# A change to a kernel

A Trainium2 kernel in raw Bass. Each change is traced through the code before it is run; then its result is given, and at the end why.

## The inputs

From the reference program:

~~~python
D_MODEL = 1024
BATCH = 1
SEQ = 1024
DEPTH = 1
CHUNK = 64
POOL_WIDTH = D_MODEL // 2
POOL_WINDOWS = (2, 4, 8, 16)
N_POOL_GROUPS = len(POOL_WINDOWS)
POOL_GROUP = POOL_WIDTH // N_POOL_GROUPS
ATTN_WIDTH = D_MODEL - POOL_WIDTH
HEAD_DIM = 64
N_HEADS = ATTN_WIDTH // HEAD_DIM
Q_BLOCK = 128
IN_WIDTH = POOL_WIDTH + 3 * ATTN_WIDTH + N_HEADS
N_EXPERTS = 32
TOP_K = 4
D_EXPERT = D_MODEL
SWIGLU_LIMIT = 7.0
SWIGLU_ALPHA = 1.702
EXPERT_BLOCK = 128
RMS_EPS = 1e-5
kernel_name = 'hybrid_pool_fox_moe_block'
_drawn_inputs = setup_inputs
def setup_inputs(seed: int = 0) -> dict:
    key = jax.random.key(seed)
    ks = jax.random.split(key, 16)
    f32 = jnp.float32
    L = DEPTH
    def nrm(k, shape, scale):
        return jax.random.normal(k, shape, f32) * scale
    return {
        'x': nrm(ks[0], (BATCH, SEQ, D_MODEL), 1.0),
        'g_mix': 1.0 + nrm(ks[1], (L, D_MODEL), 0.05),
        'w_in': nrm(ks[2], (L, D_MODEL, IN_WIDTH), D_MODEL ** -0.5),
        'b_forget': 2.0 + nrm(ks[3], (L, N_HEADS), 0.5),
        'w_pool': nrm(ks[4], (L, N_POOL_GROUPS, POOL_GROUP, POOL_GROUP), POOL_GROUP ** -0.5),
        'pool_scale': 1.0 + nrm(ks[5], (L, POOL_WIDTH), 0.1),
        'w_out': nrm(ks[6], (L, D_MODEL, D_MODEL), D_MODEL ** -0.5),
        'g_ffn': 1.0 + nrm(ks[7], (L, D_MODEL), 0.05),
        'w_router': nrm(ks[8], (L, D_MODEL, N_EXPERTS), D_MODEL ** -0.5),
        'b_router': nrm(ks[9], (L, N_EXPERTS), 0.01),
        'w_up': nrm(ks[10], (L, N_EXPERTS, D_MODEL, 2 * D_EXPERT), D_MODEL ** -0.5),
        'b_up': nrm(ks[11], (L, N_EXPERTS, 2 * D_EXPERT), 0.01),
        'w_down': nrm(ks[12], (L, N_EXPERTS, D_EXPERT, D_MODEL), D_EXPERT ** -0.5),
        'b_down': nrm(ks[13], (L, N_EXPERTS, D_MODEL), 0.01),
        'g_final': 1.0 + nrm(ks[14], (D_MODEL,), 0.05),
    }
def setup_inputs(seed=0):
    import zlib
    import numpy as np
    out = dict(_drawn_inputs(seed))
    spreads = {}
    factors = {'b_up': 8.0, 'b_down': 8.0}
    for name, (base, spread) in spreads.items():
        noise = np.random.default_rng([zlib.crc32(name.encode()), seed]).standard_normal(out[name].shape)
        drawn = base * np.exp(spread * noise) if base else spread * noise
        out[name] = __import__('jax').numpy.asarray(drawn.astype(out[name].dtype))
    for name, factor in factors.items():
        out[name] = (out[name] * factor).astype(out[name].dtype)
    return out
~~~

## The kernel

This version passes the check below. Parts that the changes do not touch are left out, as marked.

~~~python
from contextlib import ExitStack, nullcontext
import numpy as np
import concourse.bass as bass
from concourse import mybir
F32 = mybir.dt.float32
F32R = mybir.dt.float32r
BF16 = mybir.dt.bfloat16
I32 = mybir.dt.int32
U32 = mybir.dt.uint32
ALU = mybir.AluOpType
ACT = mybir.ActivationFunctionType
AX = mybir.AxisListType
P = 128
D = 1024
S = 1024
KT = D // P
NT = S // P
PW = 512
NG = 4
PAD = 16
AW = 512
HD = 64
NH = AW // HD
# ... lines 24 to 29 left out
CW = 512
NCH = 6
# ... lines 32 to 40 left out
U_PIECES = KT - NATIVE
AHEAD = 2
PIECES = U_PIECES + 4
SLOT = (0, 2, 1, 3, 0, 4, 1, 2, 0, 3, 1, 4)
class Map:
    def __init__(self, nc, at, end):
        self.nc, self.at, self.end = nc, at, end
    def take(self, name, shape, dt, at=None):
        size = 1
        for n in shape[1:]:
            size *= n
        size *= 2 if dt == BF16 else 4
        off = self.at if at is None else at
        if at is None:
            self.at += (size + 31) // 32 * 32
            assert self.at <= self.end, (name, self.at, self.end)
        return self.nc.alloc_sbuf_tensor_at(name, shape, dt, offset=off)
def build(nc, x, g_mix, w_in, b_forget, w_pool, pool_scale, w_out, g_ffn, w_router, b_router,
          w_up, b_up, w_down, b_down, g_final, ident_in, out):
    ctx = ExitStack()
    with ctx:
        def sem(name):
            return ctx.enter_context(nc.semaphore(name))
# ... lines 64 to 72 left out
        raw_at = keep.at
        raw = [keep.take(f"weights{i}", [P, KT, CW], F32) for i in range(NCH)]
        raw_r = [keep.take(f"weights{i}_r", [P, KT, CW], F32R, at=raw_at + 4 * KT * CW * i) for i in range(NCH)]
        yp_hi = keep.take("y_pool_hi", [P, 4, S], F32R, at=raw_at + 4 * KT * CW * 2)
        ya_hi = keep.take("y_attn_hi", [P, 4, S], F32R, at=raw_at + 4 * KT * CW * 3)
        h_rest = keep.take("h_t_rest", [P, KT, S], F32R, at=raw_at + 4 * KT * CW * 4)
        ident = keep.take("ident", [P, P], F32)
# ... lines 80 to 86 left out
        ps = ctx.enter_context(nc.psum_tensor("ps", [P, 8 * 512], F32))
        psum = [ps[:, i * 512:(i + 1) * 512] for i in range(8)]
# ... lines 89 to 115 left out
        QS = [m.take(f"q_stack{i}", [P, S], F32R) for i in range(2)]
        KS = [m.take(f"k_stack{i}", [P, S], F32R) for i in range(2)]
        maskb = m.take("mask", [P, P], BF16)
        s_on = sem("attn_consts")
# ... lines 120 to 133 left out
        u_at = m.at
# ... lines 135 to 137 left out
        pout = [m.take(f"pool_out{i}", [P, S], F32) for i in range(2)]
# ... lines 139 to 142 left out
        QK_ROWS = HD + 2
        QA = [m.take(f"q_and_ones{i}", [P, S], F32R, at=u_at + 4 * S * i) for i in range(2)]
        KA = [m.take(f"k_rest_and_neg_c{i}", [P, S], F32R, at=u_at + 4 * S * (2 + i)) for i in range(2)]
        VH = [m.take(f"v_head{i}", [P, NT, HD], F32, at=pout_at + 4 * NT * HD * i) for i in range(2)]
        wp = m.take("w_pool_sb", [P, NG, P], F32)
        wf = m.take("w_f", [P, KT, NH], F32)
        wf_r = m.take("w_f_rounded_and_rest", [P, KT, 32 + NH], F32R)
        psc = m.take("pool_scale_col", [P, NG], F32)
        bfc = m.take("b_forget_col", [NH, 1], F32)
# ... lines 152 to 157 left out
        N_V, N_U, N_Q, GRP = 0, NT, NT + 8, NT + 24
# ... lines 159 to 171 left out
        s_wf = sem("w_f_split")
        s_wi = [sem(f"w_in_landed{i}") for i in range(4)]
        s_wo = [sem(f"w_out_landed{i}") for i in range(2)]
        W_SLOT, HI_SLOT = (0, 2, 0, 2), (1, 3, 1, 3)
        s_g = sem("proj_group")
        s_ge = [sem("proj_even_evacuated"), sem("proj_odd_evacuated")]
        s_st = [sem(f"proj_stored{i}") for i in range(4)]
        s_qh = sem("qk_rounded")
# ... lines 180 to 186 stand in the diff
        s_fa = sem("forget_act")
        s_fx = sem("neg_log_f_done")
        s_nc = sem("neg_c_stored")
        s_rc = sem("rcount_set")
        s_uv = sem("pool_dve")
        s_pm = sem("pool_product")
        s_pe = sem("pool_evacuated")
        s_ps = [sem(f"pool_stored{i}") for i in range(2)]
# ... lines 195 to 197 left out
        count = 4
        for g in range(NG):
            count += (g + 1) + 3
            POOL_DONE.append(count)
        def quarter(t, q):
            return t[:, 2 * q:2 * q + 2, :]
        def load_qk(sp, h, s):
            q = bass.ds(h * HD, HD)
            for part in range(2):
                sp.dma_start(QS[s][part * HD:(part + 1) * HD].bitcast(F32), qk_d[0, part, q]).then_inc(s_ld[s], 16)
            for part in range(2):
                sp.dma_start(KS[s][part * HD:(part + 1) * HD].bitcast(F32), qk_d[1, 0, q]).then_inc(s_ld[s], 16)
            sp.dma_start(QA[s][0:HD].bitcast(F32), qk_d[0, 0, q]).then_inc(s_ld[s], 16)
            sp.dma_start(KA[s][0:HD].bitcast(F32), qk_d[1, 1, q]).then_inc(s_ld[s], 16)
            sp.dma_start(KA[s][HD:QK_ROWS].bitcast(F32), negc_d[bass.ds(h, 1)].rearrange("h a s -> (h a) s")).then_inc(s_ld[s], 16)
        def load_v(eng, h, s):
            q = bass.ds(h * HD, HD)
            eng.dma_start(VH[s][:], v_d[:, q].rearrange("(k p) d -> p k d", p=P)).then_inc(s_lv[s], 16)
        with nc.Block() as block:
            def w_round(act, c, q):
# ... lines 218 to 221 left out
                act.activation(quarter(raw_r[HI_SLOT[c]], q), quarter(raw[W_SLOT[c]], q), ACT.Copy).then_inc(s_va, 1)
            def w_rest(dve, c, q):
                dve.wait_ge(s_va, 4 * c + q + 1)
                dve.tensor_tensor(quarter(raw_r[W_SLOT[c]], q), quarter(raw[W_SLOT[c]], q),
                                  quarter(raw_r[HI_SLOT[c]], q).bitcast(F32), ALU.subtract).then_inc(s_vb, 1)
            def h_round(act, i):
                for b in range(2):
                    act.wait_ge(s_tr, 2 * i + b + 1)
                    act.activation(hT_r[:, 4 * b:4 * b + 4, i * P:(i + 1) * P],
                                   psum[4 + b][:].rearrange("p (k t) -> p k t", k=4), ACT.Copy).then_inc(s_hh, 1)
            def h_take_rest(dve, i):
                for b in range(2):
                    dve.wait_ge(s_hh, 2 * i + b + 1)
                    k, tok = slice(4 * b, 4 * b + 4), slice(i * P, (i + 1) * P)
                    dve.tensor_tensor(h_rest[:, k, tok], psum[4 + b][:].rearrange("p (k t) -> p k t", k=4),
                                      hT_r[:, k, tok].bitcast(F32), ALU.subtract).then_inc(s_hl, 1)
            def stored_before(slot):
                k = slot // 4
                return 16 * min(k, 2) + 32 * max(k - 2, 0)
            def store(sp, n):
                if n < N_U:
                    sp.wait_ge(s_ge[n % 2], n // 2 + 1)
                    sp.dma_start(v_d[n * P:(n + 1) * P, :], stage[n % 4][:]).then_inc(s_st[n % 4], 16)
# ... lines 245 to 248 left out
                sp.dma_start(qk_d[ft // 4, 0, rows, cols], stage_hi[n % 4][:].bitcast(F32)).then_inc(s_st[n % 4], 16)
                sp.wait_ge(s_ql, n - N_Q + 1)
                sp.dma_start(qk_d[ft // 4, 1, rows, cols], stage_lo[n % 4][:].bitcast(F32)).then_inc(s_st[n % 4], 16)
            @block.sync
            def _(sp):
                sp.dma_start(grow[0:1, :], g_mix).then_inc(s_c, 16)
                sp.dma_start(xt[0][:], x_rows[0:P, :]).then_inc(s_x[0], 16)
                sp.dma_start(ident[:], ident_in).then_inc(s_id, 16)
                sp.dma_start(xt[1][:], x_rows[P:2 * P, :]).then_inc(s_x[1], 16)
                for i in range(2, NT):
# ... lines 259 to 262 left out
                    if i == 3:
                        sp.dma_start(raw[W_SLOT[1]][:], pro_chunks[1]).then_inc(s_wi[1], 16)
                sp.dma_start(wf[:], cols(w_in0, PW + 3 * AW, NH)).then_inc(s_c2, 16)
# ... lines 266 to 272 left out
                sp.dma_start(raw[W_SLOT[2]][:], pro_chunks[2]).then_inc(s_wi[2], 16)
                sp.wait_ge(s_g, N_Q)
                sp.dma_start(raw[W_SLOT[3]][:], pro_chunks[3]).then_inc(s_wi[3], 16)
                for n in range(N_Q, GRP):
                    store(sp, n)
                    if n == N_Q + 12:
                        for slot in range(2):
                            sp.wait_ge(s_st[slot], stored_before(N_Q + slot + 4))
                        sp.wait_ge(s_on, 4)
# ... lines 282 to 286 left out
            def _(pool):
# ... lines 288 to 294 left out
                pool.memset(maskb[:], 0.0).then_inc(s_on, 1)
                pool.wait_ge(s_on, 1)
                pool.affine_select(out=maskb[:], in_=maskb[:], pattern=[[-1, P]], compare_op=ALU.is_ge,
                                   fill=NEG, base=0, channel_multiplier=1).then_inc(s_on, 1)
# ... lines 299 to 301 left out
                for s in range(2):
                    pool.wait_ge(s_on, 2 + s)
                    pool.memset(QA[s][HD:QK_ROWS].bitcast(F32), 1.0).then_inc(s_on, 1)
                pool.wait_ge(s_ps[0], 16 * NG // 2)
                pool.wait_ge(s_ps[1], 16 * NG // 2)
                for slot in range(4):
                    pool.wait_ge(s_st[slot], stored_before(8))
                for head in range(2):
                    load_v(pool, head, head)
            def evac(eng, n):
                eng.wait_ge(s_g, n + 1)
                if N_U <= n < N_Q:
                    g, half = divmod(n - N_U, 2)
                    if g >= 2:
                        eng.wait_ge(s_uv, POOL_DONE[g - 2])
                    dst = ubuf[g % 2][:, PAD + half * 512:PAD + half * 512 + 512]
                else:
                    if n >= 4:
                        eng.wait_ge(s_st[n % 4], stored_before(n))
                    dst = stage[n % 4][:]
                if n % 2 == 0:
                    eng.activation(dst, psum[n % 4][:], ACT.Copy).then_inc(s_ge[0], 1)
                else:
                    eng.tensor_copy(dst, psum[n % 4][:]).then_inc(s_ge[1], 1)
            def qk_scale(n):
                return HD ** -0.5 if n < N_Q + 8 else 1.0
            def qk_round(act, n):
                act.wait_ge(s_g, n + 1)
                act.wait_ge(s_st[n % 4], stored_before(n - 8))
# ... lines 331 to 336 left out
            def _(act):
# ... lines 338 to 404 left out
            def _(dve):
# ... lines 406 to 453 left out
                for g in range(NG):
# ... lines 455 to 460 left out
                    src, w = u, 1
                    for lev in range(g + 1):
                        dst = usum[lev % 2]
# ... lines 464 to 470 left out
                        src, w = dst, 2 * w
                    other = usum[(g + 1) % 2]
                    dve.wait_ge(s_uv, cnt)
                    dve.scalar_tensor_tensor(out=other[:, PAD:], in0=src[:, PAD:], scalar=1.0 / w,
                                             in1=u[:, PAD:], op0=ALU.mult, op1=ALU.subtract).then_inc(s_uv, 1)
                    cnt += 1
                    dve.wait_ge(s_uv, cnt)
                    dve.tensor_tensor(src[:, PAD:PAD + w - 1], src[:, PAD:PAD + w - 1], rc[:, 0:w - 1], ALU.mult).then_inc(s_uv, 1)
                    cnt += 1
                    dve.wait_ge(s_uv, cnt)
                    dve.tensor_tensor(other[:, PAD:PAD + w - 1], src[:, PAD:PAD + w - 1],
                                      u[:, PAD:PAD + w - 1], ALU.subtract).then_inc(s_uv, 1)
# ... lines 483 to 487 left out
                for n in range(N_Q, GRP):
# ... lines 489 to 494 left out
                    if n == N_Q + 8:
                        dve.wait_ge(s_nh, 1)
                        dve.tensor_tensor(ncl[:], negc[:], nch[:].bitcast(F32), ALU.subtract).then_inc(s_nl, 1)
            @block.tensor
            def _(pe):
# ... lines 500 to 562 left out
                def split_product(o, w, w_rest, half):
                    tok = slice(half * 512, half * 512 + 512)
# ... lines 565 to 570 left out
                for half in range(2):
                    pe.wait_ge(s_hl, 8 * half + 8)
                    tok = slice(half * 512, half * 512 + 512)
                    for k in range(KT):
                        pe.matmul(psum[6 + half][0:32 + NH, :], wf_r[:, k, :], hT_r[:, k, tok], start=(k == 0), stop=False)
                        last = pe.matmul(psum[6 + half][0:32 + NH, :], wf_r[:, k, :], h_rest[:, k, tok], start=False,
                                         stop=(k == KT - 1))
                    last.then_inc(s_f, 1)
                for n in range(N_U, GRP):
# ... lines 580 to 583 left out
                    w, rest, f = raw_r[HI_SLOT[c]], raw_r[W_SLOT[c]], slice(t * P, (t + 1) * P)
                    split_product(psum[n % 4][:], lambda k: w[:, k, f], lambda k: rest[:, k, f], half).then_inc(s_g, 1)
                    if half == 1 and n >= N_U + 5 and (n - N_U - 5) // 2 < NG:
                        pool_product((n - N_U - 5) // 2)
        m = phase()
        m.end = attn_end
        ya_at = m.at
        ya_lo = m.take("y_attn_lo", [P, 4, S], F32R)
        mix_at = m.at
        prb = [m.take(f"prob_big{i}", [P, S], F32) for i in range(2)]
# ... lines 594 to 601 stand in the diff
        rrs = m.take("row_sum_inv", [P, 16], F32)
        assert m.at <= pout_at
        m.at = pout_at + 4 * NT * HD * 2
# ... lines 605 to 635 stand in the diff
            return (pts if n % 2 else ptb)[n // 2 % 2]
        def logits_at(n):
            return psum[4] if n % 2 else psum2[n // 2 % 2]
        def banks_until(n):
            return 3 * (n // 2) + (3 if n % 2 else 2)
# ... lines 641 to 845 stand in the diff
        msk = m2.take("chosen", [P, NT, NE], BF16)
        ios = m2.take("iota_slot", [P, SLOTS], BF16)
        tok2 = m2.take("token_id", [P, NT, 2], BF16)
        m2 = Map(nc, mix_end + 4 * (4 * S + D), late_at)
        tri = m2.take("tri", [P, P], BF16)
        onb = m2.take("ones_b", [P, P], BF16)
        trif = m2.take("tri_f", [P, P], F32)
# ... lines 853 to 923 left out
        part = m.take("last_part", [NE, ITEMS], F32)
# ... lines 925 to 930 left out
        m.at, m.end = moe_at, late_at
# ... lines 932 to 957 left out
        m.at = yp_at
# ... lines 959 to 974 left out
        m.at = yp_at + 4 * 4 * S
# ... lines 976 to 980 left out
        BLK = (P, SLOTS - P)
# ... lines 982 to 1019 left out
        with nc.Block() as block:
            def class_ends(eng):
                return [eng.value_load(nit[0:1, c:c + 1], min_val=c + 2, max_val=MAX_ITEMS) for c in range(NCLS)]
            def last_item(eng):
                return eng.value_load(nit[0:1, NCLS:NCLS + 1], min_val=NCLS - 1, max_val=MAX_ITEMS)
            def by_width(eng, ends, narrow, item):
                last_narrow = eng.value_load(nit[0:1, NCLS + 1:], min_val=1, max_val=MAX_ITEMS)
                with eng.Fori(0, last_narrow) as i:
                    narrow(i, 1)
                with eng.Fori(last_narrow, ends[0]) as i:
                    narrow(i, 2)
                for w, first, last in zip(WIDTHS[1:], ends, ends[1:]):
                    with eng.Fori(first, last) as i:
                        item(i, w, 2)
            def before_last(eng, i, w, n_items):
                return eng.If(i + 1 < n_items) if w == WIDTHS[-1] else nullcontext()
            def x_evac(eng, i, parity, blocks=2):
                for r in range(parity, 4, 2):
                    eng.wait_ge(s_xt, 4 * i + r + 1)
                    for b in range(blocks):
                        dst = xg[:, 2 * r:2 * r + 2, b * P:b * P + BLK[b]]
                        src = psum[4 + r][:, 2 * b * P:2 * (b + 1) * P].rearrange("p (k t) -> p k t", k=2)[:, :, 0:BLK[b]]
                        if parity == 0:
                            last = eng.activation(dst, src, ACT.Copy)
                        else:
                            last = eng.tensor_copy(dst, src)
                    last.then_inc(s_xe[parity], 1)
            @block.sync
            def _(sp):
                for i in range(NT):
# ... lines 1050 to 1055 stand in the diff
                        for r in range(2):
                            sp.dma_start(bst[r * NE:(r + 1) * NE, :], b_up[0]).then_inc(s_dl, 16)
                            sp.dma_start(bst[(r + 2) * NE:(r + 3) * NE, 0:D], b_down[0]).then_inc(s_dl, 16)
                sp.wait_ge(s_ex, 3)
                sp.dma_start(h2g_d.rearrange("(i p) r -> p i r", p=P)[:, :, D:ROW], gall[:]).then_inc(s_gs, 16)
                sp.wait_ge(s_tb, 1)
                e0 = sp.value_load(tab[0:1, 0:1], min_val=0, max_val=NE - 1)
                for c in range(NCH):
# ... lines 1064 to 1067 left out
                    sp.dma_start(rows_of(raw[c], 2 if c < 4 else 4), narrow_chunk(e0, c)).then_inc(s_raw[c], 16)
                def next_chunks(i, narrow):
                    e = sp.value_load(tab[0:1, bass.ds(i + 1, 1)], min_val=0, max_val=NE - 1)
                    for c in range(NCH):
                        sp.wait_ge(s_pd, i * NCH + (c + 1))
                        if narrow:
                            sp.dma_start(rows_of(raw[c], 2 if c < 4 else 4), narrow_chunk(e, c)).then_inc(s_raw[c], 16)
                        else:
                            sp.dma_start(raw[c][:], item_chunk(e, c)).then_inc(s_raw[c], 16)
                with sp.Fori(0, last_narrow) as i:
                    next_chunks(i, True)
                with sp.Fori(last_narrow, n_items - 1) as i:
# ... lines 1080 to 1087 left out
                sp.dma_start(gfin[:], g_final.unsqueeze(0).to_broadcast([P, D])).then_inc(s_gf, 16)
# ... lines 1089 to 1092 left out
            def _(pool):
# ... lines 1094 to 1137 left out
                pool.sem_inc(s_sd, 1)
# ... lines 1139 to 1151 left out
                with pool.Fori(0, n_items - 1) as i:
# ... lines 1153 to 1161 left out
                    pool.sem_inc(s_sd, 1)
# ... lines 1163 to 1177 left out
            def _(act):
# ... lines 1179 to 1185 left out
                def h2_t(i, b):
# ... lines 1187 to 1189 left out
                    act.activation(h2t[i % 2][:, 4 * b:4 * b + 4, :], psum[4 + b][:].rearrange("p (k t) -> p k t", k=4),
                                   ACT.Copy).then_inc(s_te, 1)
                def h2_rows(i):
                    act.wait_ge(s_xi, i + 1)
                    act.activation(h2r[i % 4][:], h2r[i % 4][:], ACT.Copy, scale=rst2[:, i:i + 1]).then_inc(s_h2, 1)
# ... lines 1195 to 1256 left out
                def round_piece(i, j):
                    c, src = piece_of(raw, j)
# ... lines 1259 to 1363 left out
            def _(dve):
                step = [0]
                def done(ins):
# ... lines 1367 to 1423 left out
                count, over, rest = sm[:, 0:1], sm[:, 1:2], sm[:, 2:3]
# ... lines 1425 to 1529 left out
                def evac(i, w, c, e):
# ... lines 1531 to 1544 left out
                    dve.scalar_tensor_tensor(out=tm[:, :, 0:w], in0=ln_[:, :, 0:w], scalar=1.0 - LIMIT, in1=gl[:, :, 0:w],
                                             op0=ALU.max, op1=ALU.mult).then_inc(s_tm, 1)
                    dve.wait_ge(s_tm, 2 * i + part + 1)
                    dve.wait_ge(s_sg, 2 * i + part + 1)
                    dve.tensor_tensor(hid[:, 4 * part:4 * part + 4, 0:w], tm[:, :, 0:w], sg[:, :, 0:w],
                                      ALU.mult).then_inc(s_hf, 1)
                def gate_in(i):
# ... lines 1552 to 1555 left out
                    dve.tensor_copy(gn[:, 0:1], rows[0][:, bass.ds(e + D, 1)]).then_inc(s_gn, 2)
                def x_rest(i):
                    dve.wait_ge(s_xe[0], 2 * i + 1)
                    dve.tensor_tensor(xl[:, 0:4 - NATIVE, :], psum[4][:, NATIVE * P:].rearrange("p (k t) -> p k t", k=4 - NATIVE),
                                      xh[:, 0:4 - NATIVE, :].bitcast(F32), ALU.subtract).then_inc(s_xe[1], 1)
                    dve.wait_ge(s_xe[0], 2 * i + 2)
                    dve.tensor_tensor(xl[:, 4 - NATIVE:, :], psum[5][:].rearrange("p (k t) -> p k t", k=4),
                                      xh[:, 4 - NATIVE:, :].bitcast(F32), ALU.subtract).then_inc(s_xe[1], 1)
                def piece_rest(i, j):
# ... lines 1565 to 1568 left out
                    ins = dve.tensor_tensor(piece_of(raw_r, j)[1], piece_of(raw, j)[1], wh[SLOT[j]][:].bitcast(F32), ALU.subtract)
# ... lines 1570 to 1576 left out
                def hidden_rows(i, part):
                    dve.wait_ge(s_evd, 4 * i + 2 * part + 2)
                    dve.wait_ge(s_sg, 2 * i + part + 1)
                    dve.scalar_tensor_tensor(out=hdr[part][:], in0=psum[part][:], scalar=LIMIT, in1=lnr[:],
                                             op0=ALU.min, op1=ALU.mult).then_inc(s_tm, 1)
                    dve.wait_ge(s_tm, 2 * i + part + 1)
                    dve.scalar_tensor_tensor(out=hdr[part][:], in0=sgr[:], scalar=s7[:], in1=hdr[part][:],
                                             op0=ALU.min, op1=ALU.mult).then_inc(s_hf, 1)
                def hidden_t_rest(i, part):
                    dve.wait_ge(s_uh, 2 * i + part + 1)
                    h = slice(4 * part, 4 * part + 4)
                    dve.tensor_tensor(ul[:, h, :], psum[6 + part][:].rearrange("p (k t) -> p k t", k=4),
                                      uh[:, h, :].bitcast(F32), ALU.subtract).then_inc(s_ul, 1)
# ... lines 1590 to 1633 left out
                dve.tensor_copy(gn[:, 0:1], rows[0][:, bass.ds(e + D, 1)]).then_inc(s_gn, 1)
# ... lines 1635 to 1639 left out
                def item(i, w, blocks):
# ... lines 1641 to 1644 left out
                    dve.tensor_copy(selx[:], pme[:, bass.ds(e, 1)].to_broadcast([P, P])).then_inc(s_bs, 2)
# ... lines 1646 to 1667 left out
                def scaled_rows(dst, src, j):
                    dve.wait_ge(s_fa2, 2 * j + 2)
                    dve.reciprocal(fs[:, 2 * NT + 4 + j:2 * NT + 5 + j], fs[:, NT + 2 + j:NT + 3 + j]).then_inc(s_fo, 1)
                    dve.wait_ge(s_fo, 2 * j + 1)
                    dve.scalar_tensor_tensor(out=dst, in0=src, scalar=fs[:, 2 * NT + 4 + j:2 * NT + 5 + j],
                                             in1=gfin[:], op0=ALU.mult, op1=ALU.mult).then_inc(s_fo, 1)
# ... lines 1674 to 1679 left out
                dve.wait_ge(s_yx, 1)
                dve.tensor_tensor(yr[1][0:BLK[1], :], yr[1][0:BLK[1], :], arow[1][0:BLK[1], :], ALU.add).then_inc(s_fy, 1)
                for half in range(2):
                    dve.wait_ge(s_pd, last * NCH + (half + 5))
                    h = slice(half * 512, half * 512 + 512)
                    dve.scalar_tensor_tensor(out=yr[0][:, h], in0=psum[2 * half][:], scalar=gc[:, 0:1], in1=arow[0][:, h],
                                             op0=ALU.mult, op1=ALU.add).then_inc(s_fy, 1)
                for b in (1, 0):
# ... lines 1688 to 1694 stand in the diff
                        pe.wait_ge(s_ol, 3 * NH // 2)
                    if i >= 2:
                        pe.wait_ge(s_x2, 2 * (i - 2) + half + 1)
                    o = psum[2 * (i % 2) + half][:]
                    for k in range(KT):
                        hi = yp_hi[:, k, tok] if k < 4 else ya_hi[:, k - 4, tok]
                        lo = yp_lo[:, k, tok] if k < 4 else ya_lo[:, k - 4, tok]
                        pe.matmul(o, hi, raw_r[half][:, k, :], start=(k == 0), stop=False)
                        pe.matmul(o, hi, raw_r[4 + half][:, k, :], start=False, stop=False)
                        last = pe.matmul(o, lo, raw_r[half][:, k, :], start=False, stop=(k == KT - 1))
                        between(k)
                    last.then_inc(s_og, 1)
                def h2_transpose(i, k):
# ... lines 1708 to 1712 left out
                    last = pe.transpose(psum[4 + b][:, j * P:(j + 1) * P], h2r[i % 4][:, k * P:(k + 1) * P], ident[:])
                    if j == 3:
                        last.then_inc(s_tt, 1)
                def route(i, k):
                    if k == 0:
                        if i == 0:
                            pe.wait_ge(s_mc, 64)
# ... lines 1720 to 1810 left out
                def split_down(i, w, blocks, x_next):
# ... lines 1812 to 1829 left out
                    for c, part in ((4, 0), (5, 0), (4, 1), (5, 1)):
# ... lines 1831 to 1834 left out
                        if part == 1:
                            pe.matmul(o, selx[:], tb_r[:, (c - 4) * CW:(c - 3) * CW], start=False, stop=True).then_inc(s_pd, 1)
# ... lines 1837 to 1841 left out
                def narrow(i, blocks):
# ... lines 1843 to 1910 left out
                    def down_rounded(pair):
                        slot, part = SLOT[U_PIECES + pair], pair // 2
# ... lines 1913 to 1979 left out
def kernel(**inputs):
# ... lines 1981 to 1984 left out
    for name in _INS + ["identity"]:
        a = np.eye(P, dtype=np.float32) if name == "identity" else np.ascontiguousarray(inputs[name])
        arrays[f"in_{name}"] = a
        args.append(nc.dram_tensor(f"in_{name}", a.shape, mybir.dt.from_np(a.dtype), kind="ExternalInput").ap())
    args.append(nc.dram_tensor("out_0", (1, S, D), F32, kind="ExternalOutput").ap())
# ... lines 1990 to 1992 left out
~~~

## The check

Each version is built for the chip and then run in the instruction-level simulator with its race detector on. The run must end, and the outputs must be finite and agree with the reference within bounds. A version can fail by a data race, a semaphore race, a deadlock, NaN or inf, wrong values, a read of memory that it has not written, or a refusal by the build. The simulator fills memory that was never written with NaN and refuses most reads of bytes that still belong to an earlier tile.

## Change 1, to the kernel above

~~~diff
--- before.py
+++ after.py
@@ -180,7 +180,7 @@
         s_ql = sem("qk_rest_done")
         s_nh = sem("neg_c_rounded_done")
         s_nl = sem("neg_c_rest_done")
-        s_ld = [sem(f"head_landed{i}") for i in range(2)]
+        s_ld = [sem(f"head_landed{i}") for i in range(4)]
         s_lv = [sem(f"v_head_landed{i}") for i in range(2)]
         s_f = sem("forget_logits")
         s_fv = sem("forget_dve")
@@ -594,8 +594,8 @@
         prs = [m.take(f"prob_small{i}", [P, 512], F32) for i in range(2)]
         ptb = [m.take(f"prob_t_big{i}", [P, NT, P], F32) for i in range(2)]
         pts = [m.take(f"prob_t_small{i}", [P, NT // 2, P], F32) for i in range(2)]
-        ytok = m.take("y_attn_rows", [P, NT, 2 * HD], F32)
         assert m.at <= grow_at
+        late_head_at = m.at
         m.at = u_at + 4 * S * 4
         nmx = m.take("neg_max", [P, 16], F32)
         rsm = m.take("row_sum", [P, 16], F32)
@@ -605,31 +605,42 @@
         yp_at = m.at
         ypool = m.take("y_pool", [P, 4, S], F32)
         yp_lo = m.take("y_pool_lo", [P, 4, S], F32R, at=yp_at)
+        gfr_at = m.at
         gfr = m.take("g_ffn_row", [P, D], F32)
+        yinv = m.take("y_scale", [P, 2 * P], F32)
+        ysc = m.take("y_scaled", [P, 2, P], F32)
+        m.at = gfr_at + 4 * D
+        assert late_head_at + 4 * S * 3 <= u_at
+        for part, (tiles, name, dt) in enumerate(((QS, "q_stack", F32R), (KS, "k_stack", F32R), (QA, "q_and_ones", F32R),
+                                                  (KA, "k_rest_and_neg_c", F32R))):
+            tiles.append(m.take(f"{name}2", [P, S], dt, at=late_head_at + 4 * S * part if part < 3 else gfr_at))
+            tiles.append(m.take(f"{name}3", [P, S], dt, at=raw_at + 4 * KT * CW * (part // 2) + 4 * S * (2 + part % 2)))
         mix_end = m.at - 4 * (4 * S + D)
         s_mc = sem("mix_consts")
         s_oh = sem("out_proj_rounded")
         s_ol = sem("out_proj_rest_done")
-        QT = 2 * NT
+        TILES = NH * NT
         ORDER = (7, 0, 6, 1, 5, 2, 4, 3)
-        TB = 3 * NT
-        OUTER, INNER = 0, 1
+        HEAD_SLOT = (0, 1, 2, 3, 0, 1, 2, 0)
+        GROUPS = TILES // 4
         s_S = [sem("logits_big"), sem("logits_small")]
         s_nm = [sem("neg_max_big_done"), sem("neg_max_small_done")]
         s_P = [sem("exp_big_done"), sem("exp_small_done")]
         s_rr = sem("row_sum_inv_done")
         s_T = sem("prob_transposed")
-        s_E = [sem("pt_even_done"), sem("pt_odd_done")]
+        s_E = [sem("pt_even_done"), sem("pt_odd_done"), sem("pt_second_small_done")]
         s_O = sem("attn_product")
-        s_Oy = sem("y_rows_normed")
-        s_yT = [sem("y_outer_transposed"), sem("y_inner_transposed")]
-        s_yh = [sem("y_outer_rounded"), sem("y_inner_rounded")]
-        s_yl = [sem("y_outer_rest_done"), sem("y_inner_rest_done")]
-        P_AHEAD = (2, 1)
+        s_Ri = sem("y_scale_spread")
+        s_Re = sem("y_scale_copied")
+        s_y = sem("y_scaled_done")
+        s_yh = sem("y_rounded")
+        s_yl = sem("y_rest_done")
         def tile_of(n):
-            return n // NT % 2, ORDER[n % NT]
-        def nth(j, n):
-            return NT * j + n // 2 + 1
+            return n // 2 % 2, ORDER[2 * (n // 4 % 4) + n % 2]
+        def head_of(n):
+            return 2 * (n // 16) + n // 2 % 2
+        def head_loads(n):
+            return 112 * sum(HEAD_SLOT[h] == HEAD_SLOT[head_of(n)] for h in range(head_of(n) + 1))
         def prob(n):
             return (prs if n % 2 else prb)[n // 2 % 2]
         def prob_t(n):
@@ -641,205 +652,201 @@
         def banks(n):
             first, tiles = 3 * (n // 2) + 2 * (n % 2), tile_of(n)[1] + 1
             return [(first + b, 4 * b, min(4, tiles - 4 * b)) for b in range(1 if n % 2 else 2)]
-        def four_tiles(y, j, part):
-            pairs = y[:, bass.ds(j, 1), :].rearrange("p o (a b t) -> p (o a) b t", a=4, b=2)
-            return pairs[:, 0::3] if part == OUTER else pairs[:, 1:3]
-        def ahead(eng, j, n, step):
-            if n < QT:
-                step(j, n)
-            else:
-                with eng.If(j + 1 < NH // 2):
-                    step(j, n)
-        def before(j):
-            return nc.s_assert_within(j - 1, 0, NH // 2 - 2, skip_runtime_bounds_check_because="it runs only where j > 0")
+        def emptied(tb):
+            if tb % 2 == 0:
+                return s_E[0], tb // 2 + 1
+            if tb % 6 == 5:
+                return s_E[2], tb // 6 + 1
+            return s_E[1], 2 * (tb // 6) + (1 if tb % 6 == 1 else 2)
+        def two_tiles(y, g):
+            i = g % 4
+            return y[:, g // 4, :].rearrange("p (a t) -> p a t", t=P)[:, i:8 - i:7 - 2 * i, :]
         with nc.Block() as block:
             @block.sync
             def _(sp):
                 for slot in range(4):
                     sp.wait_ge(s_st[slot], stored_before(GRP - 8 + slot))
                 sp.dma_start(ypool[:], yp_d.rearrange("(g p) t -> p g t", p=P)).then_inc(s_mc, 16)
-                sp.dma_start(gfr[:], g_ffn.to_broadcast([P, D])).then_inc(s_mc, 16)
                 for half in range(2):
                     sp.dma_start(raw[4 + half][:], pro_chunks[4 + half]).then_inc(s_wo[half], 16)
-                with sp.Fori(0, NH // 2 - 1) as j:
-                    for s in range(2):
-                        sp.wait_ge(s_S[1], NT * j + NT // 2 * (s + 1))
-                        load_qk(sp, 2 * j + 2 + s, s)
+                for head in range(2, NH):
+                    if head >= 4:
+                        before = max(h for h in range(head) if HEAD_SLOT[h] == HEAD_SLOT[head])
+                        sp.wait_ge(s_S[1], 8 * (before // 2) + 7 + before % 2)
+                    load_qk(sp, head, HEAD_SLOT[head])
             @block.gpsimd
             def _(pool):
-                with pool.Fori(0, NH // 2 - 1) as j:
-                    for s in range(2):
-                        pool.wait_ge(s_O, QT * j + NT * (s + 1) + 4)
-                        load_v(pool, 2 * j + 2 + s, s)
-            def evac_pt(eng, j, n, parity):
+                for slot in range(4):
+                    pool.wait_ge(s_st[slot], stored_before(GRP - 8 + slot))
+                for s in range(2, 4):
+                    pool.wait_ge(s_on, 2 + s)
+                    pool.memset(QA[s][HD:QK_ROWS].bitcast(F32), 1.0).then_inc(s_on, 1)
+                for j in range(1, NH // 2):
+                    for h2 in range(2):
+                        pool.wait_ge(s_O, 8 * j)
+                        load_v(pool, 2 * j + h2, h2)
+            def evac_pt(eng, n, mine):
                 for tb, k0, blocks in banks(n):
-                    if tb % 2 != parity:
+                    done, count = emptied(tb)
+                    if done not in mine:
                         continue
-                    eng.wait_ge(s_T, TB * j + 6 + tb + 1)
-                    eng.wait_ge(s_O, QT * j + n + 1)
+                    eng.wait_ge(s_T, tb + 1)
+                    if n >= 4:
+                        eng.wait_ge(s_O, 2 * (n // 4) - 1 + n % 2)
                     dst = prob_t(n)[:, k0:k0 + blocks, :]
-                    src = psum[5 + parity][:, 0:blocks * P].rearrange("p (k t) -> p k t", t=P)
-                    if parity == 0:
-                        eng.activation(dst, src, ACT.Copy).then_inc(s_E[0], 1)
+                    src = psum[5 + tb % 2][:, 0:blocks * P].rearrange("p (k t) -> p k t", t=P)
+                    if done is s_E[1]:
+                        eng.tensor_copy(dst, src).then_inc(done, 1)
                     else:
-                        eng.tensor_copy(dst, src).then_inc(s_E[1], 1)
+                        eng.activation(dst, src, ACT.Copy).then_inc(done, 1)
             @block.scalar
             def _(act):
-                act.sem_inc(s_P[0], P_AHEAD[0])
-                act.sem_inc(s_P[1], P_AHEAD[1])
-                act.sem_inc(s_E[0], 1)
-                def exp(j, n):
-                    w, c = (tile_of(n)[1] + 1) * P, n % QT
-                    act.wait_ge(s_nm[n % 2], nth(j, n))
-                    act.wait_ge(s_T, TB * j + 6 + banks_until(n - 4))
+                def exp(n):
+                    w, c = (tile_of(n)[1] + 1) * P, n % 16
+                    act.wait_ge(s_nm[n % 2], n // 2 + 1)
+                    if n >= 4:
+                        act.wait_ge(s_T, banks_until(n - 4))
                     act.activation(prob(n)[:, 0:w], logits_at(n)[:, 0:w], ACT.Exp, bias=nmx[:, c:c + 1],
                                    accum_out=rsm[:, c:c + 1]).then_inc(s_P[n % 2], 1)
-                def round_y(j, part):
-                    act.wait_ge(s_yT[part], j + 1)
-                    act.activation(four_tiles(ya_hi, j, part), psum[5 + part][:].rearrange("p (a b t) -> p a b t", a=2, b=2),
-                                   ACT.Copy).then_inc(s_yh[part], 1)
-                exp(0, 0)
-                exp(0, 1)
-                with act.Fori(0, NH // 2) as j:
-                    for n in range(QT):
-                        if n == 1:
-                            with act.If(j > 0):
-                                round_y(before(j), INNER)
-                        if n == QT - 1:
-                            round_y(j, OUTER)
-                        evac_pt(act, j, n, 0)
-                        ahead(act, j, n + 2, exp)
-                        if n == 5:
-                            act.wait_ge(s_mc, 32)
-                            act.activation(yp_hi[:, bass.ds(j, 1), :], ypool[:, bass.ds(j, 1), :], ACT.Copy).then_inc(s_oh, 1)
-                        if n in (9, 13):
-                            half = (n - 9) // 4
-                            act.wait_ge(s_wo[half], 16)
-                            q = bass.ds(j * 2, 2)
-                            act.activation(raw_r[half][:, q, :], raw[4 + half][:, q, :], ACT.Copy).then_inc(s_oh, 1)
-                round_y(NH // 2 - 1, INNER)
+                def copy_scale(g):
+                    act.wait_ge(s_Ri, g + 1)
+                    act.activation(yinv[:], psum[7][:, 2 * P:], ACT.Copy).then_inc(s_Re, 1)
+                def round_y(g):
+                    act.wait_ge(s_y, g + 1)
+                    act.activation(two_tiles(ya_hi, g), ysc[:], ACT.Copy).then_inc(s_yh, 1)
+                exp(0)
+                exp(1)
+                for n in range(TILES):
+                    g, j = n // 4, n // 16
+                    evac_pt(act, n, (s_E[0], s_E[2]))
+                    if n + 2 < TILES:
+                        exp(n + 2)
+                    if n % 4 == 1 and g >= 1:
+                        round_y(g - 1)
+                    if n % 4 == 3:
+                        copy_scale(g)
+                    if n % 16 == 6:
+                        act.wait_ge(s_mc, 16)
+                        act.activation(yp_hi[:, j, :], ypool[:, j, :], ACT.Copy).then_inc(s_oh, 1)
+                    if n % 16 in (10, 14):
+                        half = (n % 16 - 10) // 4
+                        if j == 2 and half == 0:
+                            act.wait_ge(s_S[1], 16)
+                        act.wait_ge(s_wo[half], 16)
+                        q = slice(2 * j, 2 * j + 2)
+                        act.activation(raw_r[half][:, q, :], raw[4 + half][:, q, :], ACT.Copy).then_inc(s_oh, 1)
+                round_y(GROUPS - 1)
             @block.vector
             def _(dve):
-                dve.sem_inc(s_E[1], 1)
-                dve.sem_inc(s_yl[OUTER], 1)
-                dve.sem_inc(s_yl[INNER], 1)
-                dve.sem_inc(s_Oy, 1)
-                def neg_max(j, n):
-                    w, c = (tile_of(n)[1] + 1) * P, n % QT
-                    dve.wait_ge(s_S[n % 2], nth(j, n))
+                def neg_max(n):
+                    w, c = (tile_of(n)[1] + 1) * P, n % 16
+                    dve.wait_ge(s_S[n % 2], n // 2 + 1)
                     dve.tensor_reduce(nmx[:, c:c + 1], logits_at(n)[:, 0:w], AX.X, ALU.max,
                                       negate=True).then_inc(s_nm[n % 2], 1)
-                def sum_inv(j, n):
-                    dve.wait_ge(s_P[n % 2], nth(j, n) + P_AHEAD[n % 2])
-                    dve.reciprocal(rrs[:, n:n + 1], rsm[:, n:n + 1]).then_inc(s_rr, 1)
-                def y_rows(j, n):
-                    h2, qi = tile_of(n)
-                    dve.wait_ge(s_O, QT * j + n + 5)
-                    dve.wait_ge(s_rr, QT * j + n + 1)
-                    dve.tensor_scalar(ytok[:, qi, h2 * HD:(h2 + 1) * HD], psum[7][:, 0:HD], rrs[:, n:n + 1], None,
-                                      ALU.mult).then_inc(s_Oy, 1)
-                def rest_y(j, part):
-                    dve.wait_ge(s_yh[part], j + 1)
-                    dve.tensor_tensor(four_tiles(ya_lo, j, part), psum[5 + part][:].rearrange("p (a b t) -> p a b t", a=2, b=2),
-                                      four_tiles(ya_hi, j, part).bitcast(F32), ALU.subtract).then_inc(s_yl[part], 1)
+                def sum_inv(n):
+                    c = n % 16
+                    dve.wait_ge(s_P[n % 2], n // 2 + 1)
+                    dve.reciprocal(rrs[:, c:c + 1], rsm[:, c:c + 1]).then_inc(s_rr, 1)
+                def scale_y(g):
+                    dve.wait_ge(s_Re, g + 1)
+                    dve.wait_ge(s_O, 2 * g + 2)
+                    dve.tensor_tensor(ysc[:], psum[7][:, 0:2 * P].rearrange("p (a t) -> p a t", t=P),
+                                      yinv[:].rearrange("p (a t) -> p a t", t=P), ALU.mult).then_inc(s_y, 1)
+                def rest_y(g):
+                    dve.wait_ge(s_yh, g + 1)
+                    dve.tensor_tensor(two_tiles(ya_lo, g), ysc[:], two_tiles(ya_hi, g).bitcast(F32),
+                                      ALU.subtract).then_inc(s_yl, 1)
                 for n in (0, 1, 2):
-                    neg_max(0, n)
-                with dve.Fori(0, NH // 2) as j:
-                    for n in range(QT):
-                        evac_pt(dve, j, n, 1)
-                        if n == 1:
-                            with dve.If(j > 0):
-                                rest_y(before(j), INNER)
-                        if n == QT - 1:
-                            rest_y(j, OUTER)
-                        sum_inv(j, n)
-                        if n % 2 == 0:
-                            if n >= 1:
-                                y_rows(j, n - 1)
-                            ahead(dve, j, n + 4, neg_max)
-                        else:
-                            ahead(dve, j, n + 2, neg_max)
-                            y_rows(j, n - 1)
-                        if n == 7:
-                            dve.wait_ge(s_oh, 3 * j + 1)
-                            dve.tensor_tensor(yp_lo[:, bass.ds(j, 1), :], ypool[:, bass.ds(j, 1), :],
-                                              yp_hi[:, bass.ds(j, 1), :].bitcast(F32), ALU.subtract).then_inc(s_ol, 1)
-                        if n in (11, 15):
-                            half = (n - 11) // 4
-                            dve.wait_ge(s_oh, 3 * j + half + 2)
-                            q = bass.ds(j * 2, 2)
-                            dve.tensor_tensor(raw_r[4 + half][:, q, :], raw[4 + half][:, q, :],
-                                              raw_r[half][:, q, :].bitcast(F32), ALU.subtract).then_inc(s_ol, 1)
-                        if n == QT - 1:
-                            y_rows(j, n)
-                rest_y(NH // 2 - 1, INNER)
+                    neg_max(n)
+                for n in range(TILES):
+                    g, j = n // 4, n // 16
+                    evac_pt(dve, n, (s_E[1],))
+                    sum_inv(n)
+                    ahead = n + (2 if n % 2 else 4)
+                    if ahead < TILES:
+                        neg_max(ahead)
+                    if n % 4 == 0 and g >= 1:
+                        scale_y(g - 1)
+                    if n % 4 == 2 and g >= 1:
+                        rest_y(g - 1)
+                    if n % 16 == 7:
+                        dve.wait_ge(s_oh, 3 * j + 1)
+                        dve.tensor_tensor(yp_lo[:, j, :], ypool[:, j, :], yp_hi[:, j, :].bitcast(F32),
+                                          ALU.subtract).then_inc(s_ol, 1)
+                    if n % 16 in (11, 15):
+                        half = (n % 16 - 11) // 4
+                        dve.wait_ge(s_oh, 3 * j + half + 2)
+                        q = slice(2 * j, 2 * j + 2)
+                        dve.tensor_tensor(raw_r[4 + half][:, q, :], raw[4 + half][:, q, :],
+                                          raw_r[half][:, q, :].bitcast(F32), ALU.subtract).then_inc(s_ol, 1)
+                scale_y(GROUPS - 1)
+                rest_y(GROUPS - 1)
             @block.tensor
             def _(pe):
-                pe.sem_inc(s_T, 6)
-                pe.sem_inc(s_O, 4)
                 pe.wait_ge(s_on, 4)
-                def logits(j, n):
-                    h2, qi = tile_of(n)
-                    if n % NT == 0:
-                        pe.wait_ge(s_ld[h2], 112 * j + 112 * (n // QT + 1))
-                    pe.wait_ge(s_P[n % 2], nth(j, n))
+                def logits(n):
+                    (h2, qi), s = tile_of(n), HEAD_SLOT[head_of(n)]
+                    if n % 16 in (0, 2):
+                        if n == 16:
+                            pe.wait_ge(s_on, 6)
+                        pe.wait_ge(s_ld[s], head_loads(n))
+                    free = n // 2 - (0 if n % 2 else 1)
+                    if free >= 1:
+                        pe.wait_ge(s_P[n % 2], free)
                     w, o = (qi + 1) * P, logits_at(n)
                     for c0 in range(0, w, 512):
                         c1 = min(c0 + 512, w)
                         keys, q = slice(c0, max(c1, c0 + 256)), slice(qi * P, (qi + 1) * P)
-                        pe.matmul(o[:, keys], QS[h2][:, q], KS[h2][:, keys], start=True, stop=False)
-                        pe.matmul(o[:, keys], QA[h2][0:QK_ROWS, q], KA[h2][0:QK_ROWS, keys],
+                        pe.matmul(o[:, keys], QS[s][:, q], KS[s][:, keys], start=True, stop=False)
+                        pe.matmul(o[:, keys], QA[s][0:QK_ROWS, q], KA[s][0:QK_ROWS, keys],
                                   start=False, stop=c1 < w)
                     pe.matmul(o[:, w - P:w], identb[:], maskb[:], start=False, stop=True).then_inc(s_S[n % 2], 1)
-                def transposes(j, n):
-                    pe.wait_ge(s_P[n % 2], nth(j, n) + P_AHEAD[n % 2])
+                def transposes(n):
+                    pe.wait_ge(s_P[n % 2], n // 2 + 1)
                     for tb, k0, blocks in banks(n):
-                        pe.wait_ge(s_E[tb % 2], TB // 2 * j + tb // 2 + 1)
-                        if tb == 0:
-                            pe.wait_ge(s_yl[OUTER], j + 1)
-                        if tb == 3:
-                            pe.wait_ge(s_yl[INNER], j + 1)
+                        if tb >= 2:
+                            pe.wait_ge(*emptied(tb - 2))
                         for b in range(blocks):
                             last = pe.transpose(psum[5 + tb % 2][:, b * P:(b + 1) * P],
                                                 prob(n)[:, (k0 + b) * P:(k0 + b + 1) * P], ident[:])
                         last.then_inc(s_T, 1)
-                def product(j, n):
-                    h2, qi = tile_of(n)
-                    for e in range(2):
-                        pe.wait_ge(s_E[e], TB // 2 * j + 1 + (banks_until(n) + 1 - e) // 2)
-                    pe.wait_ge(s_Oy, QT * j + n + 1)
-                    if n % NT == 0:
-                        pe.wait_ge(s_lv[h2], 16 * j + 16)
+                def spread_scale(g):
+                    pe.wait_ge(s_rr, 4 * g + 4)
+                    if g >= 1:
+                        pe.wait_ge(s_y, g)
+                    for kind in (0, 1):
+                        for h2 in range(2):
+                            n = 4 * g + 2 * h2 + kind
+                            c = (3 - kind) * P
+                            last = pe.matmul(psum[7][h2 * HD:(h2 + 1) * HD, c:c + P],
+                                             rrs[:, n % 16:n % 16 + 1].to_broadcast([P, HD]), ident[:], start=True, stop=True)
+                    last.then_inc(s_Ri, 1)
+                def product(g, kind):
+                    first = 4 * g + kind
+                    for n in (first, first + 2):
+                        for tb, _, _ in banks(n):
+                            pe.wait_ge(*emptied(tb))
+                    if g % 4 == 0 and kind == 0:
+                        for h2 in range(2):
+                            pe.wait_ge(s_lv[h2], 16 * (g // 4 + 1))
+                    qi = tile_of(first)[1]
+                    c = (1 - kind) * P
                     for k in range(qi + 1):
-                        last = pe.matmul(psum[7][:, 0:HD], prob_t(n)[:, k, :], VH[h2][:, k, :], start=(k == 0), stop=(k == qi))
+                        for h2 in range(2):
+                            last = pe.matmul(psum[7][h2 * HD:(h2 + 1) * HD, c:c + P], VH[h2][:, k, :],
+                                             prob_t(first + 2 * h2)[:, k, :], start=(k == 0), stop=(k == qi))
                     last.then_inc(s_O, 1)
-                def y_outer(j):
-                    pe.wait_ge(s_E[0], TB // 2 * j + TB // 2 + 1)
-                    pe.wait_ge(s_Oy, QT * j + 13)
-                    for b, t in enumerate((0, 1, 6, 7)):
-                        last = pe.transpose(psum[5][:, b * P:(b + 1) * P], ytok[:, t, :], ident[:])
-                    last.then_inc(s_yT[OUTER], 1)
-                def y_inner(j, evacuated):
-                    pe.wait_ge(s_E[1], evacuated)
-                    pe.wait_ge(s_Oy, QT * j + QT + 1)
-                    for b, t in enumerate((2, 3, 4, 5)):
-                        last = pe.transpose(psum[6][:, b * P:(b + 1) * P], ytok[:, t, :], ident[:])
-                    last.then_inc(s_yT[INNER], 1)
                 for n in (0, 1, 2):
-                    logits(0, n)
-                with pe.Fori(0, NH // 2) as j:
-                    for n in range(QT):
-                        if n == 1:
-                            with pe.If(j > 0):
-                                y_inner(before(j), TB // 2 * j + 2)
-                        if n == QT - 1:
-                            y_outer(j)
-                        transposes(j, n)
-                        ahead(pe, j, n + (2 if n % 2 else 4), logits)
-                        if n >= 1:
-                            product(j, n - 1)
-                    product(j, QT - 1)
-                y_inner(NH // 2 - 1, TB // 2 * (NH // 2) + 1)
+                    logits(n)
+                for n in range(TILES):
+                    transposes(n)
+                    ahead = n + (2 if n % 2 else 4)
+                    if ahead < TILES:
+                        logits(ahead)
+                    if n % 4 == 3:
+                        spread_scale(n // 4)
+                        product(n // 4, 0)
+                        product(n // 4, 1)
         m = Map(nc, mix_at, mix_end)
         late_at = end - 2 * (NT * NE + SLOTS + 2 * NT)
         m2 = Map(nc, late_at, end)
@@ -1050,6 +1057,8 @@
                     if i >= 2:
                         sp.wait_ge(s_x2, 2 * (i - 1))
                     sp.dma_start(xr[i % 2][:], x_rows[i * P:(i + 1) * P, :]).then_inc(s_xr[i % 2], 16)
+                    if i == 0:
+                        sp.dma_start(gfr[:], g_ffn.to_broadcast([P, D])).then_inc(s_mc, 16)
                     if i == 1:
                         sp.dma_start(wr[:], w_router[0].rearrange("(k p) e -> p k e", p=P)).then_inc(s_mc, 16)
                         sp.dma_start(brr[:], b_router.to_broadcast([P, NE])).then_inc(s_mc, 16)
@@ -1688,7 +1697,7 @@
                     scaled_rows(yr[b][:], yr[b][:], NT + 1 - b)
             @block.tensor
             def _(pe):
-                pe.wait_ge(s_mc, 32)
+                pe.wait_ge(s_yl, GROUPS)
                 def out_proj(i, half, between):
                     tok = slice(i * P, (i + 1) * P)
                     if i == 0:
~~~

### Trace

1. Hunks in order.
- `s_ld` grows to 4 semaphores.
- `ytok` goes; `late_head_at` marks free space after `pts`.
- New `yinv`, `ysc` above `gfr`; QS/KS/QA/KA get slots 2 and 3 (slot 2: `late_head_at`, KA[2] on `gfr`; slot 3: upper halves of `raw[0]`, `raw[1]`); `HEAD_SLOT`, `s_E[2]`, `s_Ri`, `s_Re`, `s_y`, `s_yh`, `s_yl`; new `tile_of`, `head_of`, `head_loads`.
- The attention block is unrolled over 64 tiles; products are transposed, two heads share `psum[7]`; scale spread by matmul into `psum[7][:, 256:512]`.
- The `gfr` load moves to the next block.
- PE there waits on `s_yl` in place of `s_mc`.

2. Indices. Group g holds n = 4g..4g+3; n and n+2 share qi, with h2 = 0 and 1. g=0: qi 7 (even n), 0 (odd n); g=3: qi 4, 3. `product` puts kind 0 at c=128, kind 1 at c=0. `two_tiles` with i=0 gives `0:8:7` = tiles 0, 7; i=3 gives `3:5:1` = tiles 3, 4. So a=0 is the small tile, matching columns 0:128. `spread_scale` puts kind 1 at c=256, kind 0 at c=384, so `yinv` a=0 is kind 1. `rrs[:, c]` broadcast as lhsT times `ident` gives out[m, t] = rrs[t]. The layouts agree.

3. `emptied`. n=0: tb 0, 1; n=1: tb 2; n=2: tb 3, 4; n=3: tb 5. ACT takes even tb and tb%6==5, DVE tb%6 in 1, 3. Counts: tb 7 gives `s_E[1]` 3, tb 9 gives 4, tb 11 gives `s_E[2]` 2, tb 94 gives `s_E[0]` 48. Each equals that engine's running count. PE reuses bank 5+tb%2 after `emptied(tb - 2)`. For qi=4, banks are (0,4),(4,1): both non-empty.

4. `prob_t` reuse: `s_O >= 2 * (n // 4) - 1 + n % 2`. n=4 and n=6 need 1 (product(0,0) read both big buffers); n=5, 7 need 2; n=63 needs 30. Correct readers in each case.

5. Logits and exp. `logits(4)` waits `s_P[0] >= 1` (exp(0), `psum2[0]`); `logits(3)` waits `s_P[1] >= 1` (exp(1), `psum[4]`). exp follows `neg_max` through `s_nm`. exp(n) waits `s_T >= banks_until(n - 4)`: n=4 gives 2, the end of transposes(0). `nmx` column c is rewritten by neg_max(n+16) behind `s_S`, which is behind `s_P` of a later exp of the same parity. `rsm` and `rrs` reuse spans four groups of `s_rr`, `s_y` waits.

6. Head loads. `head_loads`: heads 0–3 give 112, head 4 (slot 0) 224, head 5 224, head 6 224, head 7 336; `load_qk` has 7 DMAs, 112. Head 4 waits `s_S[1] >= 7`: logits(13), head 0's last odd tile; its last even tile, logits(12), is issued at loop step 8, before logits(13) at step 11. Head 5: 8 = logits(15). Head 6: 15 = logits(29). Head 7: before=4, 23 = logits(45). The Trainium skill, TensorE page, states that matmuls start and end in program order, so one count covers the earlier readers. No slot has two heads in flight.

7. Aliases of slot 3. `raw[0]` is 16 KiB; QS[3] sits at 8–12 KiB (k 4,5), KS[3] at 12–16 (k 6,7); QA[3], KA[3] likewise in `raw[1]`. ACT writes `raw_r[half][:, 2j:2j+2]`; j=2 first reaches 8 KiB. The guard `act.wait_ge(s_S[1], 16)` is logits(31), head 3's last; logits(30) was issued at step 26, earlier. Later writes follow on ACT behind that wait. The load of slot 3 follows the `s_st` waits on the last stores, downstream of the last projections reading `raw`. KA[2] on `gfr`: head 6 ends at logits(61) in this block, and `gfr` loads in the next. `yinv` 1 KiB plus `ysc` 1 KiB lie above `gfr`; whether anything else live sits there depends on lines left out.

8. `s_on`. Pool memsets QA[2], QA[3] give 5, 6; `pe.wait_ge(s_on, 6)` precedes logits(16), the first use of slot 2. The waits `s_on >= 4, 5` chain the increments. The memset touches rows 64:66, the DMA rows 0:64: disjoint.

9. V loads. j=1 waits `s_O >= 8` = product(3,1), the last reader of both VH. product(4,0) waits `s_lv >= 32`. Ordered.

10. `ysc`, `yinv`. scale_y(g) overwrites `ysc` after rest_y(g-1), which waited `s_yh >= g`, so ACT's round_y(g-1) is done. The DVE read by rest_y(g-1) precedes the DVE write by scale_y(g) with no direct wait; `s_yl` is not waited on in this block. Does a chain cover it? scale_y(g) waits `s_Re >= g+1`, behind `s_Ri`, behind `s_rr >= 4g+4`, which is sum_inv(4g+3), issued after rest_y(g-1) at step 4g+2 on the in-order DVE queue. copy_scale(g) overwrites `yinv` behind spread(g), which waited `s_y >= g`. Both are covered.

11. Accumulation in `psum[7]`. The two heads write partitions 0:64 and 64:128, different quadrants, so their `start=True` flags do not clear each other. Kind 1 starts after kind 0 has finished; it clears bits, not data.

12. Bank 7 across engines. PE at n%4==3 issues `spread_scale(g)`, `product(g, 0)`, `product(g, 1)`. ACT's copy_scale(g) waits `s_Ri >= g + 1` and reads `psum[7][:, 2 * P:]` on all 128 partitions. Is `product` kept out of bank 7 during that read? Its waits are `emptied(tb)` and `s_lv`; no PE line waits on `s_Re`. For g=0, product(0,0) waits for tb 0, 1, 3, 4, evacuated at steps 0 and 2. product(0,1) waits for tb 2, 5; tb 5 is ACT's evacuation at step 3, which comes before copy_scale(0) in ACT's order, so it implies nothing about the copy. Conversely, copy_scale has no wait on `s_O`. Thus 16 matmuls into columns 128:256 start directly after the increment that releases ACT's read of columns 256:512 of the same bank and quadrants. The Trainium skill, PSUM page, states that a TensorE write and a ScalarE read in one bank × quadrant collide even at disjoint columns. The pair is unordered at g=0 and in all 16 groups.

13. Other bank 7 pairs: scale_y(g) waits `s_Re` and `s_O >= 2g+2`; spread(g+1) waits `s_y >= g+1`. These are ordered.

14. Deadlock. transposes(5) needs `emptied(6)`: ACT evac at step 4, `s_O >= 1`, issued by PE at step 3. spread(1) needs `s_y >= 1`: DVE step 4, after neg_max(8), whose logits(8) PE issues at step 4 behind exp(4). round_y(0) at ACT step 5 needs the same `s_y`. spread(0) needs sum_inv(3), behind exp(3) at ACT step 1. No cycle closes.

15. `s_mc`. In this block only `ypool` increments it, so `act.wait_ge(s_mc, 16)` is exact. The total stays 64 for `pe.wait_ge(s_mc, 64)`. The removed wait `s_mc >= 32` covered `gfr`; the first reader of `gfr` is left out.

16. Weighing. The unordered ACT read and PE write in bank 7 (step 12) is present on every schedule and arises at group 0, ahead of anything in the next block. Possible but unshown: a build refusal of the broadcast lhsT, or an unguarded `gfr` read. A pass would need the detector to judge PSUM by bytes only, since the columns are disjoint. The forecast is a data race by PSUM bank conflict.

Verdict before the run: it fails with a data race (chance of passing: 27 in 100).

### Result

The version failed with a data race.

~~~text
PsumBankConflict: PSUM bank conflict (core 0): Activation READ(ps) and the earlier PE WRITE(ps) both use PSUM bank 7, partitions 0-31, and nothing orders them: the earlier instruction is PE instruction #936 and engine Activation is only synchronized with PE instructions through #925.
Prior Instruction I-2835 :  PE Matmult out=[dt.float32@ps_set+3712:[[4096, 64], [1, 128]]] in=[dt.float32@prob_t_big0_1729_set+640:[[1024, 128], [1, 128]], dt.float32@v_head0_107_set+320:[[512, 128], [1, 64]]] start_tensor_calc=False stop_tensor_calc=False tile_size=(128, 64) tile_position=(0, 0) 
Current Instruction I-1852 : ACT Activation wait:S[y_scale_spread]>=1 out=[dt.float32@y_scale_1739_set:[[256, 128], [1, 256]]] in=[dt.float32@ps_set+3840:[[4096, 128], [1, 256]], 0, 1, 0] func=ActivationFunctionType.Copy  update:S[y_scale_copied]++1
~~~

## Trying a fix

Step 12 found this: copy_scale(0) on Activation reads from 3840 while product(0, 0), at k=5 and h2=0, writes from 3712, both in bank 7; PE #936 lies past the synchronized #925. The product must wait for `s_Re`, the copy's completion, before its first matmul.

~~~diff
--- before.py
+++ after.py
@@ -830,4 +830,5 @@
                         for h2 in range(2):
                             pe.wait_ge(s_lv[h2], 16 * (g // 4 + 1))
+                    pe.wait_ge(s_Re, g + 1)
                     qi = tile_of(first)[1]
                     c = (1 - kind) * P
~~~

Every product of group g now starts after copy_scale(g), and the next spread already waits on `s_y`, so all bank 7 accesses are ordered. No cycle arises: copy_scale(g) follows exp(4g + 5), whose logits PE issues before spread_scale(g), and an evacuation needing only group g - 1's products. The remaining risk is in the next block, where the moved `gfr` load needs a guard at a reader in left-out lines. That risk is the smaller weight. Chance of passing: 84 in 100.

The patched version passed the check.

The run confirms the order in the simulator (not run on a chip) and meets no fault over `gfr`, whose reader the forecast placed in left-out lines. The patch cures the fault: in that bank the products and the copy must not overlap, in whichever order they run. "Must wait for `s_Re`" is too strong: `copy_scale` could wait `s_O >= 2 * g + 2`. "Follows exp(4g + 5)" fails at g = 15 (`n + 2 < TILES`); "needing only" omits `s_T`.

## Why change 1 failed

The deciding rule comes from the message and from the Trainium skill, PSUM page: two engines in one bank × quadrant collide even at disjoint columns. By that page a chip is at risk too: where the two accesses meet in time it raises `PSUM_COLLISION`, and the reader mostly gets wrong data. Before the change ACT did not read the product's bank; DVE did, in `y_rows`, and `product` held PE back with `pe.wait_ge(s_Oy, QT * j + n + 1)`.

The trace in hindsight. Step 12 decided it, and step 13's orderings hold: they are what lets one wait in `product` close the gap.

The failing run settles two doubts of step 16: the build accepts the broadcast `rrs` operand, and two engines in PSUM are judged by bank and quadrant, not by bytes. Steps 7 and 15 rested on left-out lines (space above `gfr`, the first reader of `gfr`); the patched version passed with both untouched. Step 10 closed the `ysc` reuse by DVE queue order and the chain through `s_rr`, `s_Ri` and `s_Re`; the failing run stopped too early to test it, and the patched version ran through it with no race reported.

To carry over. When a change packs two results into different columns of one PSUM bank, take each ScalarE or VectorE read or write of that bank and list what the other engines do in the bank after the increment that releases it, PE's matmuls above all. Each such pair must be ordered in one direction, for example by a wait or a chain of waits, unless the quadrants differ.
